# A change to a kernel

A Trainium2 kernel in Tile. Each change is traced through the code before it is run; then its result is given, and at the end why.

## The inputs

From the reference program:

~~~python
D_MODEL = 1024
BATCH = 1
SEQ = 512
DEPTH = 2
HEAD_DIM = 64
FOX_HEADS = 8
NSA_HEADS = 8
NSA_KV_GROUPS = 2
NSA_GROUP_SIZE = NSA_HEADS // NSA_KV_GROUPS
CMP_BLOCK = 32
CMP_STRIDE = 16
SLC_BLOCK = 64
N_SELECT = 16
WINDOW = 512
Q_BLOCK = 128
POOL_WINDOWS = (2, 4, 8, 16)
POOL_GROUP = D_MODEL // len(POOL_WINDOWS)
FFN_HIDDEN = -(-8 * D_MODEL // (3 * 256)) * 256
RMS_EPS = 1e-6
NEG_INF = -1e30
BIG = 1e30
N_EVEN = (DEPTH + 1) // 2
N_ODD = DEPTH // 2
MIX_WIDTH = (FOX_HEADS + NSA_HEADS) * HEAD_DIM
KV_DIM = NSA_KV_GROUPS * HEAD_DIM
IN_SIZES = (FOX_HEADS * HEAD_DIM, FOX_HEADS * HEAD_DIM, FOX_HEADS * HEAD_DIM, FOX_HEADS,
            NSA_HEADS * HEAD_DIM, KV_DIM, KV_DIM, KV_DIM, KV_DIM, KV_DIM, KV_DIM, 3 * NSA_HEADS)
IN_COLS = sum(IN_SIZES)
kernel_name = "fox_nsa_pool_hybrid_trunk"
_drawn_inputs = setup_inputs
def setup_inputs(seed: int = 0) -> dict:
    key = jax.random.key(seed)
    ks = jax.random.split(key, 13)
    f32 = jnp.float32
    dh = HEAD_DIM
    x = jax.random.normal(ks[0], (BATCH, SEQ, D_MODEL), f32)
    norm_g = 1.0 + 0.05 * jax.random.normal(ks[1], (DEPTH, 4, D_MODEL), f32)
    attn_w_in = jax.random.normal(ks[2], (N_EVEN, D_MODEL, IN_COLS), f32) * D_MODEL ** -0.5
    fox_b_f = jax.random.uniform(ks[3], (N_EVEN, FOX_HEADS), f32, 1.0, 4.0)
    nsa_cmp_pe = 0.1 * jax.random.normal(ks[4], (N_EVEN, 2, CMP_BLOCK, dh), f32)
    nsa_cmp_w1 = jax.random.normal(ks[5], (N_EVEN, 2, CMP_BLOCK * dh, dh), f32) * (CMP_BLOCK * dh) ** -0.5
    nsa_cmp_w2 = jax.random.normal(ks[6], (N_EVEN, 2, dh, dh), f32) * dh ** -0.5
    attn_w_out = jax.random.normal(ks[7], (N_EVEN, MIX_WIDTH, D_MODEL), f32) * MIX_WIDTH ** -0.5
    pool_w = jax.random.normal(ks[8], (N_ODD, len(POOL_WINDOWS), POOL_GROUP, POOL_GROUP), f32) * POOL_GROUP ** -0.5
    pool_scale = 1.0 + 0.1 * jax.random.normal(ks[9], (N_ODD, D_MODEL), f32)
    ffn_w_gate = jax.random.normal(ks[10], (DEPTH, D_MODEL, FFN_HIDDEN), f32) * D_MODEL ** -0.5
    ffn_w_up = jax.random.normal(ks[11], (DEPTH, D_MODEL, FFN_HIDDEN), f32) * D_MODEL ** -0.5
    ffn_w_down = jax.random.normal(ks[12], (DEPTH, FFN_HIDDEN, D_MODEL), f32) * FFN_HIDDEN ** -0.5
    return {"x": x, "norm_g": norm_g, "attn_w_in": attn_w_in, "fox_b_f": fox_b_f,
            "nsa_cmp_pe": nsa_cmp_pe, "nsa_cmp_w1": nsa_cmp_w1, "nsa_cmp_w2": nsa_cmp_w2,
            "attn_w_out": attn_w_out, "pool_w": pool_w, "pool_scale": pool_scale,
            "ffn_w_gate": ffn_w_gate, "ffn_w_up": ffn_w_up, "ffn_w_down": ffn_w_down}
def setup_inputs(seed=0):
    import zlib
    import numpy as np
    out = dict(_drawn_inputs(seed))
    spreads = {}
    factors = {}
    for name, (base, spread) in spreads.items():
        noise = np.random.default_rng([zlib.crc32(name.encode()), seed]).standard_normal(out[name].shape)
        drawn = base * np.exp(spread * noise) if base else spread * noise
        out[name] = __import__('jax').numpy.asarray(drawn.astype(out[name].dtype))
    for name, factor in factors.items():
        out[name] = (out[name] * factor).astype(out[name].dtype)
    return out
~~~

## The kernel

This version passes the check below. Parts that the changes do not touch are left out, as marked.

~~~python
from contextlib import ExitStack
import concourse.bass as bass
from concourse import mybir
from concourse._compat import with_exitstack
F32 = mybir.dt.float32
F32R = mybir.dt.float32r
BF16 = mybir.dt.bfloat16
AF = mybir.ActivationFunctionType
ALU = mybir.AluOpType
AX = mybir.AxisListType
P = 128
S = 512
D = 1024
KC = D // P
NT = S // P
DH = 64
FH = 2816
NF = FH // P
NCB = 31
EPS = 1e-6
NEG = -1e30
GELU_C = 1.5957691216057308
ORDER = (
    "N0 C1 K1 N1 C0 K0 V N3 N2 P0 H10 F0 Q1 H21 Q3 H11 H00 P1 H40 H61 H41 Q0 H01 H71 H50 H51 H20 H60 H70 "
    "H30 F1 H31 X20 X70 X60 X71 X61 X30 X00 X11 X10 Q2 X01 X21 X41 X31 X51 X50 X40 "
)
CFG = dict(
    order=ORDER,
    norm='vggvgvvg',
    wlo0='g',
    wlo1='ggv',
    ng=31,
    no=8,
    xe=4,
    pt=4,
    w=14,
    wr=11,
    jk=2,
    psb=(2, 2, 2, 2),
    early=('kc', 'vc'),
    hpe=50,
    hpw=0,
    wloe='g',
    dma0='01ab23',
    une='vvv',
    hup='v',
    ung='aaav',
    vlo='vvvv',
    wrest='k',
    hpa=200,
    sadd='v',
    mul='v',
    slo='v',
    tr1='W0 T0 T1 N0 W1 N1 T2 N2 R0 T3 W2 A0 A1 N3 R1 Z A2',
    eg=1,
    fin='pp',
    plo='vvv',
    lead=0,
    tr2='W0 T0 T1 E0 T2 E1 B0 T3 E2 E3 W1 B1 M0 M1 F0 F1 B2 M2 B3 R0 M3 A0 F2 F3 R1 Z A1',
    ptags=(('psO', 'psA'), ('psO', 'psS')),
)
OFF = {}
_o = 0
for _n, _s in (("fq", 512), ("fk", 512), ("fv", 512), ("ff", 8), ("nq", 512), ("kc", 128), ("vc", 128),
               ("ks", 128), ("vs", 128), ("kw", 128), ("vw", 128), ("ng", 24)):
    OFF[_n] = _o
    _o += _s
C_ID = 0
C_NSA = C_ID + P
C_FOX = C_NSA + S
C_CB = C_FOX + S
C_CM = C_CB + P
C_END = C_CM + P
def constants():
    import numpy as np
    p = np.arange(P)[:, None]
    x = np.arange(S)[None, :]
    d = x - 384 - p
    i = np.arange(4)[None, :, None]
    n = np.arange(32)[None, None, :]
    t = 128 * i + p[:, :, None]
    end = 16 * n + 31
    ok = (t >= end) & (n < NCB)
    parts = [
        np.eye(P),
        np.where(d <= 0, 8.0 * d, NEG),
        np.where(d <= 0, 0.0, NEG),
        np.where(ok, 8.0 * (end - t), NEG).reshape(P, P),
        ok.astype(np.float32).reshape(P, P),
    ]
    cst = np.concatenate(parts, axis=1).astype(np.float32)
    s = np.arange(P)[:, None]
    c = np.arange(P)[None, :]
    eye = np.eye(P)
    bands = []
    for w in (2, 4, 8, 16):
        diag = ((s <= c) & (s > c - w)) / float(w) - eye
        nxt = (s > c + P - w) / float(w)
        first = (((s <= c) & (s > c - w)) / np.minimum(c + 1, w)).astype(np.float32) - eye
        bands += [diag, nxt, first]
    return cst, np.concatenate(bands, axis=1).astype(np.float32)
@with_exitstack
def trunk(ctx: ExitStack, tc, x, norm_g, w_in, b_f, cmp_pe, cmp_w1, cmp_w2, w_out,
          pool_w, pool_scale, w_gate, w_up, w_down, cst_d, bands_d, out):
    nc = tc.nc
    PS = bass.MemoryType.PSUM
    cp = ctx.enter_context(tc.tile_pool(name="cp", bufs=1))
    sb = ctx.enter_context(tc.tile_pool(name="sb", bufs=1))
    ps = ctx.enter_context(tc.tile_pool(name="ps", bufs=2, space=PS))
    names = {}
    def nm(s):
        names[s] = names.get(s, 0) + 1
        return f"{s}_{names[s]}"
    def T(shape, tag, bufs, dt=F32, label=None):
        return sb.tile(shape, dt, tag=tag, bufs=bufs, name=nm(label or tag))
    psb = dict(zip(("psA", "psS", "psT", "psO"), CFG["psb"]))
    def G(shape, dt=F32, label="g"):
        return T(shape, "g", CFG["ng"], dt, label)
    def O(shape, dt=F32, label="o"):
        return T(shape, "o", CFG["no"], dt, label)
    def C(shape, dt=F32, label="c"):
        return T(shape, "c", 4, dt, label)
    def JK(label, n=S, dt=F32):
        return T([P, n], "jk", CFG["jk"], dt, label)
    def XE(shape, dt=F32, label="xe"):
        return T(shape, "xe", CFG["xe"], dt, label)
    def PT(shape, dt=F32, label="pt"):
        return T(shape, "pt", CFG["pt"], dt, label)
    def SC():
        return T([P, S], "sc", 2, F32, "sc")
    def SM(shape, label="sm"):
        return T(shape, "sm", 16, F32, label)
    def BANK(tag, shape=(P, S)):
        return ps.tile(list(shape), F32, tag=tag, bufs=psb[tag], name=nm(tag))
    def r32(ap):
        return ap.bitcast(F32)
    def move(dst, src):
        nc.sync.dma_start(r32(dst), r32(src))
    def cols(w, c0, n, k0=0, nk=KC):
        return w[k0 * P:(k0 + nk) * P, c0:c0 + n].rearrange("(k p) f -> p k f", p=P)
    def load_raw(src, shape):
        n, w = shape[1:]
        m = max(1, min(n, 512 // w))
        raws = []
        for a in range(0, n, m):
            raw = T([P, m, w], "wr", CFG["wr"])
            nc.sync.dma_start(raw, src[:, a:a + m, :])
            raws.append(raw)
        return raws
    cst = cp.tile([P, C_END], F32, name="cst")
    ident = cst[:, C_ID:C_ID + P]
    strip_nsa = cst[:, C_NSA:C_NSA + S]
    strip_fox = cst[:, C_FOX:C_FOX + S]
    cb = cst[:, C_CB:C_CB + P].rearrange("p (i n) -> p i n", i=4)
    cmask = cst[:, C_CM:C_CM + P].rearrange("p (i n) -> p i n", i=4)
    nc.scalar.dma_start(ident, cst_d[:, C_ID:C_ID + P])
    gn = XE([64, P], label="gn")
    nc.scalar.dma_start(gn, norm_g.rearrange("l i (k p) -> (l i k) p", p=P))
    xs = []
    early_raw = []
    for step in CFG["dma0"]:
        if step in "0123":
            xt = PT([P, D], label="x")
            nc.sync.dma_start(xt, x[0, int(step) * P:(int(step) + 1) * P, :])
            xs.append(xt)
        else:
            early_raw.append(load_raw(cols(w_in[0], OFF[CFG["early"]["ab".index(step)]], P), [P, KC, P]))
    trash = cp.tile([P, D], BF16, name="trash")
    mhalf = cp.tile([P, 1], F32, name="mhalf")
    nc.gpsimd.memset(mhalf, -0.5)
    gT = cp.tile([P, 64], F32, name="gT")
    pg = BANK("psA")
    nc.tensor.transpose(pg[:, 0:64], gn, ident[0:64, 0:64])
    nc.scalar.activation(gT, pg[:, 0:64], AF.Copy)
    peTs = cp.tile([P, 64], F32, name="peTs")
    bft = cp.tile([8, 1], F32, name="bft")
    def late_constants():
        nc.sync.dma_start(cst[:, C_NSA:], cst_d[:, C_NSA:])
        nc.sync.dma_start(bft, b_f.rearrange("a h -> h a"))
        pe2 = XE([64, P], label="pe2")
        for r in range(2):
            nc.sync.dma_start(pe2[:, r * DH:(r + 1) * DH], cmp_pe[0].rearrange("j l d -> (j l) d"))
        pp = BANK("psA")
        nc.tensor.transpose(pp[:, 0:64], pe2, ident[0:64, 0:64])
        nc.scalar.activation(peTs, pp[:, 0:64], AF.Copy)
    def split(dst_hi, dst_lo, src):
        nc.scalar.activation(dst_hi, src, AF.Copy)
        nc.vector.tensor_sub(dst_lo, src, r32(dst_hi))
    def WQ(shape, label):
        return T(shape, "wq", CFG["w"], F32R, label)
    def WQ2(shape):
        return WQ(shape, "wh"), WQ(shape, "wl")
    def load_w(src, shape, alloc=None):
        return split_w(load_raw(src, shape), alloc)
    count = {}
    def choose(key):
        pat = phase.get(key) or CFG[key]
        count[key] = count.get(key, -1) + 1
        return pat[count[key] % len(pat)]
    def next_engine(key):
        return nc.vector if choose(key) == "v" else nc.gpsimd
    def conv(hi, lo, src, key="wlo"):
        with tc.high_priority(CFG["hpw"]):
            nc.scalar.activation(hi, src, AF.Copy)
            next_engine(key).tensor_tensor(lo, src, r32(hi), op=ALU.subtract)
    def split_w(raws, alloc=None):
        his, los = [], []
        for raw in raws:
            shape = [P, raw.shape[1], raw.shape[2]]
            hi, lo = (alloc or WQ2)(shape)
            conv(hi, lo, raw)
            his += [hi[:, k, :] for k in range(shape[1])]
            los += [lo[:, k, :] for k in range(shape[1])]
        return his, los
    def pair_g(shape):
        return G(shape, F32R, "fwh"), G(shape, F32R, "fwl")
    phase = {"wlo": CFG["wloe"]}
    ncount = [0]
    def scale_rows(e, s1, s2):
        k = CFG["norm"][ncount[0] % len(CFG["norm"])]
        ncount[0] += 1
        if s2 is None:
            if k == "a":
                nc.scalar.activation(e, e, AF.Copy, scale=s1)
            else:
                (nc.vector if k == "v" else nc.gpsimd).tensor_scalar(e, e, s1, None, op0=ALU.mult)
        else:
            (nc.vector if k == "v" else nc.gpsimd).tensor_scalar(e, e, s1, s2, op0=ALU.mult, op1=ALU.mult)
    def rstd_of(ssq):
        ms = SM([P, 1], "ms")
        if ssq.shape[1] == 2:
            nc.vector.tensor_scalar(ms, ssq[:, 0:1], EPS, ssq[:, 1:2], op0=ALU.add, op1=ALU.add)
        else:
            nc.vector.tensor_scalar(ms, ssq, EPS, None, op0=ALU.add)
        rs = SM([P, 1], "rs")
        nc.gpsimd.tensor_tensor(rs, ms, mhalf, op=ALU.pow)
        return rs
    def row_rstd(src):
        ssq = SM([P, 1], "ssq")
        nc.scalar.activation(trash, src, AF.Square, scale=1.0 / 32, accum_out=ssq)
        return rstd_of(ssq)
    def norm_row(h_t, g_bc=None):
        un = XE([P, D], label="un")
        halves = [slice(a * S, (a + 1) * S) for a in range(2)]
        rs = row_rstd(h_t)
        for a, cs in enumerate(halves):
            if g_bc is None:
                next_engine("une").tensor_scalar(un[:, cs], h_t[:, cs], rs, None, op0=ALU.mult)
            elif choose("ung") == "v":
                nc.vector.scalar_tensor_tensor(un[:, cs], h_t[:, cs], rs, g_bc[a], op0=ALU.mult, op1=ALU.mult)
            else:
                nc.gpsimd.tensor_tensor(un[:, cs], h_t[:, cs], g_bc[a], op=ALU.mult)
                nc.scalar.activation(un[:, cs], un[:, cs], AF.Copy, scale=rs)
        return un
    def alloc_u():
        return T([P, KC, S], "uh", 1, F32R), T([P, KC, S], "ul", 1, F32R)
# ... lines 257 to 261 left out
        hi, lo = dst
# ... lines 263 to 270 left out
    def alloc_u():
        return T([P, KC, S], "uh", 1, F32R), T([P, KC, S], "ul", 1, F32R)
    def transpose_half(u, uns, half, gcol=None, tags=("psT",), first=0):
        cs = slice(half * 256, (half + 1) * 256)
        for k2 in range(first, KC // 2):
            ks = slice(2 * k2, 2 * k2 + 2)
            transpose_pair((u[0][:, ks, cs], u[1][:, ks, cs]), uns, (2 * k2, 2 * k2 + 1), tags[k2 % len(tags)], gcol)
    def three(psum, wh, wl, ah, al, first, last):
        nc.tensor.matmul(psum, wh, ah, start=first, stop=False)
        nc.tensor.matmul(psum, wh, al, start=False, stop=False)
        nc.tensor.matmul(psum, wl, ah, start=False, stop=last)
    def proj_T(tag, w, u, cs=slice(0, S)):
        wh, wl = w
        uh, ul = u
        pa = BANK(tag)
        for k in range(KC):
            three(pa[:, 0:cs.stop - cs.start], wh[k], wl[k], uh[:, k, cs], ul[:, k, cs], k == 0, k == KC - 1)
        return pa
# ... lines 289 to 291 left out
    uh, ul = u
    uns = [norm_row(xs[t]) for t in range(2)]
    pre = {}
    def early_half(half):
        for n_, w_ in zip(CFG["early"], early):
            if half == 0:
                pre[n_] = BANK("psO")
            cs = slice(half * 256, half * 256 + 256)
            for k in range(KC):
                three(pre[n_][:, cs], w_[0][k], w_[1][k], uh[:, k, cs], ul[:, k, cs], k == 0, k == KC - 1)
# ... lines 302 to 308 left out
    def proj0(name, c=0):
        if c == 0 and name in pre:
            return pre[name]
        return proj_T("psA", load_w(cols(w0, OFF[name] + c * P, P), [P, KC, P]), u)
    env = {}
    kcs = cp.tile([P, 2, 2, 32], F32R, name="kcs")
    kcA, kcB = kcs[:, :, 0, :], kcs[:, :, 1, :]
    nc.gpsimd.memset(r32(kcs), 0.0)
    def compress(j, name):
        peT = peTs[:, j * 32:(j + 1) * 32]
        w1 = [G([P, 8, DH], label="w1") for _ in range(2)]
        for a in range(2):
            nc.sync.dma_start(w1[a], cmp_w1[0, j, a * 1024:(a + 1) * 1024].rearrange("(l p) u -> p l u", p=P))
        w2 = cp.tile([DH, DH], F32, name=f"w2_{j}")
        nc.sync.dma_start(w2, cmp_w2[0, j])
        pa = proj0(name)
        BL = [G([P, 8, 2, NCB], label="BL") for _ in range(2)]
# ... lines 326 to 337 left out
        hx = cp.tile([DH, 64], F32, name=f"hx{j}")
        nc.vector.tensor_copy(hx[:, 0:62], ph[0:DH, 0:62])
        a = cp.tile([DH, 64], F32, name=f"ga{j}")
# ... lines 341 to 354 left out
        else:
# ... lines 356 to 359 left out
            tmp = cp.tile([32, 2, P], F32R, name="vct")
# ... lines 361 to 387 left out
    def nsa_q(c):
        pa = proj0("nq", c)
        with tc.high_priority(CFG["hpe"]):
            for b in range(2):
                qt = G([P, S], F32R, label="nq")
                sc = 2.0 ** (2 * c + b + 1)
                q = slice(b * DH, (b + 1) * DH)
                o = slice((1 - b) * DH, (2 - b) * DH)
                nc.scalar.activation(qt[q], pa[q, :], AF.Copy, scale=sc)
                nc.vector.scalar_tensor_tensor(qt[o], pa[q, :], sc, r32(qt[q]), op0=ALU.mult, op1=ALU.subtract)
                nq[2 * c + b] = qt
    def fox_qk(c):
        pq = proj0("fq", c)
        pk = proj0("fk", c)
        with tc.high_priority(CFG["hpe"]):
            for b in range(2):
# ... lines 404 to 418 left out
                fx[h] = ((qA, kA), (qB[0:DH + 4], kB[0:DH + 4]))
    def v_load(pieces, groups, alloc):
        ws = []
        width = sum(n for _, n in pieces)
# ... lines 423 to 439 left out
        return ws
    def v_proj(ws, width, put):
        per = 512 // width
        for tp in range(NT // per):
# ... lines 444 to 455 left out
    def nsa_values():
        gt = cp.tile([P, NT, 32], F32, name="gates")
        def put(t, src):
            put_nsa(t, src[:, 0:256].rearrange("p (e d) -> p e d", d=DH))
            nc.scalar.activation(gt[:, t, :], src[:, 256:288], AF.Copy)
        pieces = [(OFF["vs"], P), (OFF["vw"], P), (OFF["ng"], 24), (OFF["ff"], 8)]
        v_proj(v_load(pieces, (3, 3, 2), lambda g_, shape, label: (PT if g_ < 2 else XE)(shape, F32R, label)), 288, put)
        zf = cp.tile([P, NT, 8], F32, name="zf")
# ... lines 464 to 482 left out
    def softmax_unit(half, passes, strip, scale, gate):
        E = XE([P, 1024], label="E")
# ... lines 485 to 490 left out
        for n_, i in enumerate(its):
            N = P * (i + 1)
# ... lines 493 to 501 left out
        for n_, i in enumerate(its):
# ... lines 503 to 513 left out
        for n_, i in enumerate(its):
            N = P * (i + 1)
            e = E[:, offs[i]:offs[i] + N]
            scale_rows(e, ri[:, n_:n_ + 1], None)
        hi = PT([P, 1024], F32R, label="ph")
        lo = PT([P, 1024], F32R, label="pl")
        def blk(i, j):
            return E[:, offs[i] + j * P:offs[i] + (j + 1) * P]
# ... lines 522 to 537 left out
    def pv_list(half, unit, vfn):
        res = []
        hi, lo = unit
        c = 0
        nk = 2 if half == 0 else 4
        for j in range(nk):
            last = j == nk - 1
            w = P if last else 256
            for p_ in (hi, lo):
                res.append((vfn(j), p_[:, c:c + w], 256 - w, w))
            c += w
        return res
    def pv(groups):
        po = BANK("psO")
        mm = [m for g in groups for m in g]
        for n_, (v, p_, c, w) in enumerate(mm):
            nc.tensor.matmul(po[:, c:c + w], v, p_, start=n_ == 0, stop=n_ == len(mm) - 1, skip_group_check=True)
        return po
    OT = [None] * 8
# ... lines 557 to 562 left out
        cs = slice(half * 256, (half + 1) * 256)
# ... lines 564 to 572 left out
    def put_nsa(t, src):
        for br in range(2):
            d = G([P, 2, 192], F32R, label="vn")
            vn[br].append(d)
            o = src[:, 2 * br:2 * br + 2, :]
            nc.scalar.activation(d[:, :, 0:DH], o, AF.Copy)
            nc.vector.tensor_sub(d[:, :, DH:P], o, r32(d[:, :, 0:DH]))
            nc.scalar.activation(d[:, :, P:192], r32(d[:, :, 0:DH]), AF.Copy)
    nq = {}
    pct = {}
    def cmp_probs(g):
        X = T([P, 4, 4, 32], "jk", CFG["jk"], F32, "Xc")
# ... lines 585 to 609 left out
        PcT = [C([P, S], F32R, label="PcT") for _ in range(2)]
        split(PcT[0], PcT[1], pt)
        return PcT
    def nsa_head(h, half):
        g, r = h // 4, h % 4
        PcT, VC = pct[g], env["VC"][g]
        q = nq[h]
        sc = 2.0 ** -(h + 1)
        us = softmax_unit(half, [(q, k_) for k_ in kst["ks"][g]], strip_nsa, sc, 3 * h + 1)
        uw = softmax_unit(half, [(q, k_) for k_ in kst["kw"][g]], strip_nsa, sc, 3 * h + 2)
        cg = [(VC[:, r, :], PcT[a][:, half * 256:(half + 1) * 256], 0, 256) for a in range(2)]
        e = slice(0, P) if h % 2 == 0 else slice(DH, 192)
        po = pv([cg] + [pv_list(half, un_, lambda j: vn[br][j][:, g, e]) for br, un_ in enumerate((us, uw))])
        finish(po, 8 + h, half)
    vo = [[], []]
    def fox_head(h, half):
        uf = softmax_unit(half, fx[h], strip_fox, 1.0, None)
        po = pv([pv_list(half, uf, lambda j: vo[h // 4][j][:, h % 4, :])])
        finish(po, h, half)
    fx = {}
    def fv_part(a):
        def put(t, src):
            vt = G([P, 4, P], F32R, label="vo")
            vo[a].append(vt)
            for b in range(2):
                d = vt[:, b:4:2, :]
                o = src[:, b:4:2, :]
                hi, lo = (slice(0, DH), slice(DH, P)) if b == 0 else (slice(DH, P), slice(0, DH))
                nc.scalar.activation(d[:, :, hi], o, AF.Copy)
                nc.vector.tensor_sub(d[:, :, lo], o, r32(d[:, :, hi]))
        v_proj(v_load([(OFF["fv"] + a * 256, 256)], (4, 4), None), 256,
               lambda t, src: put(t, src.rearrange("p (e d) -> p e d", d=DH)))
    steps = {
        "C": lambda j: compress(j, ("kc", "vc")[j]),
        "K": lambda j: kst.__setitem__(("ks", "kw")[j], key_stack(("ks", "kw")[j])),
        "V": nsa_values,
        "N": nsa_q,
        "P": lambda j: pct.__setitem__(j, cmp_probs(j)),
        "F": fv_part,
        "Q": fox_qk,
        "H": nsa_head,
        "X": fox_head,
    }
    for step in CFG["order"].split():
        if step[0] in "HXP":
            with tc.high_priority(CFG["hpa"]):
                steps[step[0]](*(int(c) for c in step[1:]))
        else:
            steps[step[0]](*(int(c) for c in step[1:]))
    def split_heads(o_):
        hi, lo = (G([P, S], F32R, label=n_) for n_ in ("oh", "ol"))
        split(hi, lo, o_)
        return hi, lo
    def load_h():
        hs = []
        for t in range(NT):
            xt = PT([P, D], label="h")
            nc.sync.dma_start(xt, x[0, t * P:(t + 1) * P, :])
            hs.append(xt)
        return hs
    def bcast(row, label, where=None):
        res = []
        for a in range(2):
            t_ = (where or G)([P, S], F32, label)
            nc.sync.dma_start(t_, row[a * S:(a + 1) * S].partition_broadcast(P))
            res.append(t_)
        return res
    def down(get, nchunk, w, res):
        banks, acts = {}, {}
        def mm(o, c, k, t, wt, first, last):
            wh, wl = wt
            tok = slice(t * P, (t + 1) * P)
            nc.tensor.matmul(o, acts[c][0][:, tok], wh[k], start=first, stop=False)
            nc.tensor.matmul(o, acts[c][0][:, tok], wl[k], start=False, stop=False)
            nc.tensor.matmul(o, acts[c][1][:, tok], wh[k], start=False, stop=last)
        def src(c2, n):
            return w[c2 * 256:(c2 + 1) * 256, n * S:(n + 1) * S].rearrange("(k p) f -> p k f", p=P)
        for n in range(2):
            for t in range(NT):
                banks[t, n] = BANK(["psT", "psO", "psT", "psO"][t] if n == 0 else ["psA", "psS", "psA", "psS"][t])
            ntail = 0 if n == 0 else 8
            for c2 in range((nchunk - ntail) // 2):
                wt = load_w(src(c2, n), [P, 2, S])
                for k in range(2):
                    c = 2 * c2 + k
                    if n == 0:
                        acts[c] = get(c)
                    for t in range(NT):
                        mm(banks[t, n], c, k, t, wt, c == 0, c == nchunk - 1)
        wts = []
        for i in range(4):
            c2 = (nchunk - 8) // 2 + i
            wts.append(load_w(src(c2, 1), [P, 2, S], res(i)))
        def tail(t):
            for i in range(4):
                for k in range(2):
                    c = nchunk - 8 + 2 * i + k
                    mm(banks[t, 1], c, k, t, wts[i], c == 0, c == nchunk - 1)
            return [banks[t, 0], banks[t, 1]]
        return tail
    def post_norm(t, bk, hs, g_bc, store=False):
        sq = SM([P, 2], "sq2")
        for n in range(2):
            nc.scalar.activation(trash[:, 0:S], bk[n], AF.Square, scale=1.0 / 32, accum_out=sq[:, n:n + 1])
        rs = rstd_of(sq)
        junk = [JK("mq") for _ in range(2)]
        for n in range(2):
            nc.vector.tensor_tensor(junk[n], bk[n], g_bc[n], op=ALU.mult)
        for n in range(2):
            cs = slice(n * S, (n + 1) * S)
            if choose("hup") == "v":
                nc.vector.scalar_tensor_tensor(hs[t][:, cs], junk[n], rs, hs[t][:, cs], op0=ALU.mult, op1=ALU.add)
            else:
                nc.scalar.activation(junk[n], junk[n], AF.Copy, scale=rs)
                nc.gpsimd.tensor_tensor(hs[t][:, cs], junk[n], hs[t][:, cs], op=ALU.add)
            if store:
                (nc.sync, nc.scalar)[n].dma_start(out[0, t * P:(t + 1) * P, cs], hs[t][:, cs])
    def RAW(f):
        return (C if f < 4 else O if f < 12 else G)([P, S], F32, "act")
    class Ffn:
        def __init__(self, layer, hs, where):
            self.layer, self.hs = layer, hs
            self.u = alloc_u()
            self.uns = []
            self.acts = {}
            self.ws = {}
            self.g = bcast(norm_g[layer, 2], "g2", where)
        def weights(self, p):
            self.ws[p] = [load_w(cols(w_[self.layer], 2 * p * P, P), [P, KC, P], pair_g if p < CFG["eg"] else None)
                          for w_ in (w_gate, w_up)]
        def feed(self, t):
            self.uns.append(norm_row(self.hs[t], self.g))
        def turn(self, half):
            transpose_half(self.u, self.uns[2 * half:2 * half + 2], half, first=2 * half)
        def front(self, p):
            a = [RAW(2 * p), RAW(2 * p + 1)]
            self.acts[2 * p], self.acts[2 * p + 1] = a
            for i, tag in enumerate(("psA", "psS")):
                bank = BANK(tag)
                wh, wl = self.ws[p][i]
                for j in range(2):
                    for k in range(4):
                        c = 4 * j + k
                        three(bank[:, j * 256:(j + 1) * 256], wh[c], wl[c], self.u[0][:, c, 0:256], self.u[1][:, c, 0:256],
                              k == 0, k == 3)
                nc.scalar.activation(a[i][:, 256:], bank[:, 0:256], AF.Copy)
                nc.vector.tensor_add(a[i][:, 0:256], bank[:, 256:], a[i][:, 256:])
            nc.scalar.activation(a[0][:, 0:256], a[0][:, 0:256], AF.Silu)
            next_engine("mul").tensor_tensor(a[0][:, 0:256], a[0][:, 0:256], a[1][:, 0:256], op=ALU.mult)
        def combine(self):
            lo_, hi_ = slice(0, S), slice(S, D)
            ts = [[], [], [], []]
            for j in range(2):
                a, b = self.uns[j], self.uns[2 + j]
                t1, t2, t3, t4 = (G([P, S], label="tt") for _ in range(4))
                for o, x0, x1 in ((t1, b[:, lo_], a[:, lo_]), (t3, b[:, hi_], b[:, lo_]),
                                  (t2, b[:, hi_], t1), (t4, a[:, hi_], t2)):
                    next_engine("sadd").tensor_tensor(o, x0, x1, op=ALU.subtract)
                for m, t_ in enumerate((t1, t2, t3, t4)):
                    ts[m].append(t_)
            self.T = {}
            for n_, m in enumerate((0, 2, 3, 1)):
                his, los = [], []
                for k2 in range(2):
                    hi, lo = (G([P, 2, 256], F32R, label=l_) for l_ in ("th", "tl"))
                    transpose_pair((hi, lo), ts[m], (2 * k2, 2 * k2 + 1), "psT")
                    his += [hi[:, k, :] for k in range(2)]
                    los += [lo[:, k, :] for k in range(2)]
                self.T[m + 1] = (his, los)
        def block(self, j, t):
            return [[u_[:, 4 * j + k, t * 256:(t + 1) * 256] for k in range(4)] for u_ in self.u]
        def pair_weights(self, w_, p):
            def block(r, j):
                return load_raw(cols(w_, (2 * p + r) * P, P, 4 * j, 4), [P, 4, P])[0]
            a11, a21, a22, a12 = block(0, 0), block(1, 0), block(1, 1), block(0, 1)
            W = {}
            def put(name, src):
                hi, lo = WQ2([P, 4, P])
                conv(hi, lo, src, "slo")
                W[name] = ([hi[:, k, :] for k in range(4)], [lo[:, k, :] for k in range(4)])
            def comb(o, x0, x1, op):
                with tc.high_priority(CFG["hpw"]):
                    next_engine("sadd").tensor_tensor(o, x0, x1, op=op)
            s3 = JK("s3").rearrange("p (k c) -> p k c", k=4)
            if p not in self.ws:
                put("11", a11)
            comb(s3, a11, a21, ALU.subtract)
            comb(a21, a21, a22, ALU.add)
            comb(a11, a21, a11, ALU.subtract)
            put("s2", a11)
            yield W
            put("s3", s3)
            put("s1", a21)
            if p not in self.ws:
                put("12", a12)
            comb(a12, a12, a11, ALU.subtract)
            yield W
            put("22", a22)
            put("s4", a12)
            yield W
        def run(self):
            rest = [p for p in range(NF // 2) if p not in self.ws]
            pairs = [p for i in range(NF // 2) for l_ in ((sorted(self.ws), rest) if CFG["lead"] else (rest, sorted(self.ws))) for p in l_[i:i + 1]]
            todo = [(p, w_[self.layer]) for p in pairs for w_ in (w_gate, w_up)]
            B11, B21, B22 = self.block(0, 0), self.block(1, 0), self.block(1, 1)
            T = self.T
            def prod(o, w, b, start):
                for k in range(4):
                    wh, wl, bh, bl = w[0][k], w[1][k], b[0][k], b[1][k]
                    nc.tensor.matmul(o, wh, bh, start=start and k == 0, stop=False, skip_group_check=True)
                    nc.tensor.matmul(o, wh, bl, start=False, stop=False, skip_group_check=True)
                    nc.tensor.matmul(o, wl, bh, start=False, stop=k == 3, skip_group_check=True)
            def begin(W, p, i):
                pre = self.acts[2 * p + i] if p in self.ws else None
                m = {"pre": pre, "W": W, "a": BANK("psA"), "c": BANK("psS"), "x": XE([P, 4, 256], label="comb")}
                m["p1"], m["p6"], m["p5"], m["p7"] = m["a"][:, 0:256], m["a"][:, 256:], m["c"][:, 0:256], m["c"][:, 256:]
                if pre is None:
                    prod(m["p1"], W["11"], B11, True)
                    nc.scalar.activation(m["x"][:, 0, :], m["p1"], AF.Copy)
                prod(m["p6"], W["s2"], T[2], pre is not None)
                return m
            def middle(m):
                W, x_ = m["W"], m["x"]
                prod(m["p7"], W["s3"], T[3], True)
                prod(m["p5"], W["s1"], T[1], False)
                nc.vector.tensor_add(x_[:, 0, :], m["p6"], x_[:, 0, :] if m["pre"] is None else m["pre"][:, 256:])
                nc.vector.tensor_add(x_[:, 3, :], m["p7"], x_[:, 0, :])
                nc.vector.tensor_add(x_[:, 3, :], m["p5"], x_[:, 3, :])
                if m["pre"] is None:
                    prod(m["p1"], W["12"], B21, False)
            def end(m):
                x_ = m["x"]
                prod(m["p7"], m["W"]["22"], T[4], False)
                prod(m["p5"], m["W"]["s4"], B22, False)
                nc.vector.tensor_tensor(x_[:, 1:3, :], m["c"].rearrange("p (a b) -> p a b", a=2),
                                        x_[:, 0:1, :].to_broadcast([P, 2, 256]), op=ALU.add)
            def gate_done(m):
                x_ = m["x"]
                if m["pre"] is None:
                    nc.scalar.activation(x_[:, 0, :], m["p1"], AF.Silu)
                nc.scalar.activation(x_[:, 1:, :], x_[:, 1:, :], AF.Silu)
            def up_done(p, g, m):
                xg, xu = g["x"], m["x"]
                if m["pre"] is None:
                    self.acts[2 * p], self.acts[2 * p + 1] = RAW(2 * p), RAW(2 * p + 1)
                    nc.vector.tensor_mul(self.acts[2 * p][:, 0:256], m["p1"], xg[:, 0, :])
                next_engine("mul").tensor_tensor(self.acts[2 * p][:, 256:], xg[:, 1, :], xu[:, 1, :], op=ALU.mult)
                next_engine("mul").tensor_tensor(self.acts[2 * p + 1].rearrange("p (a b) -> p a b", a=2), xg[:, 2:, :], xu[:, 2:, :], op=ALU.mult)
            def finish_(i):
                end(ms[i])
                if i % 2 == 0:
                    gate_done(ms[i])
                else:
                    up_done(todo[i][0], ms[i - 1], ms[i])
            gens = [self.pair_weights(w_, p) for p, w_ in todo]
            ws = [next(gens[0])]
            next(gens[0])
            ms = []
            for i in range(len(todo)):
                if i + 1 < len(todo):
                    ws.append(next(gens[i + 1]))
                next(gens[i])
                if i + 1 < len(todo):
                    next(gens[i + 1])
                ms.append(begin(ws[i], todo[i][0], i % 2))
                if i:
                    finish_(i - 1)
                middle(ms[i])
            finish_(len(todo) - 1)
            wres = T_([P, 8, S], "uh", 1, F32R, "wrh"), T_([P, 8, S], "ul", 1, F32R, "wrl")
            pos = []
            def take(shape):
                pos.append(0)
                k = len(pos) - 1
                return tuple(w_[:, k:k + 1, :] for w_ in wres)
            def get(c):
                if c >= 20:
                    t_ = XE([P, 2, S], F32R, label="asp")
                    hi, lo = t_[:, 0, :], t_[:, 1, :]
                else:
                    f = G if c < 10 or c >= 16 else O if c < 14 else C
                    hi, lo = (f([P, S], F32R, label=n_) for n_ in ("ah", "al"))
                split(hi, lo, self.acts[c])
                return hi, lo
            return down(get, NF, w_down[self.layer], lambda i: take)
    T_ = T
    phase["wlo"] = CFG["wlo1"]
    hs = load_h()
    g_bc = bcast(norm_g[0, 1], "gbc")
    f0 = Ffn(0, hs, G)
    rc = [0]
    def res0(shape):
        rc[0] += 1
        f = O if rc[0] <= 4 else C if rc[0] <= 6 else G
        return tuple(f(shape, F32R, label=n_) for n_ in ("rwh", "rwl"))
    tail = down(lambda c: split_heads(OT[c]), 8, w_out[0], lambda i: res0)
    if CFG.get("stop"):
        for t in range(NT):
            post_norm(t, tail(t), hs, g_bc, store=True)
        return
    bk = {}
    def post_feed(t):
        post_norm(t, bk[t], hs, g_bc)
        f0.feed(t)
    steps = {
        "T": lambda t: bk.__setitem__(t, tail(t)),
        "W": f0.weights,
        "N": post_feed,
        "R": f0.turn,
        "A": f0.front,
        "Z": f0.combine,
    }
    for step in CFG["tr1"].split():
        steps[step[0]](*(int(c) for c in step[1:]))
    class Pool:
        def __init__(self):
            self.v = []
            self.p = []
        def prepare(self):
            b_all = [G([P, 4, P], F32R, label="band") for _ in range(4)]
            for i in range(4):
                raw = XE([P, 3, P], label="braw")
                nc.sync.dma_start(raw, bands_d[:, i * 384:(i + 1) * 384].rearrange("p (b c) -> p b c", b=3))
                nc.scalar.activation(b_all[i][:, 0:3, :], raw, AF.Copy)
                nc.vector.tensor_sub(b_all[i][:, 3, :], raw[:, 2, :], r32(b_all[i][:, 2, :]))
            self.bands = b_all
            sc_bc = bcast(pool_scale[0], "scbc")
            self.w = []
            for a in range(2):
                raws = load_raw(pool_w[0, 2 * a:2 * a + 2].rearrange("g (k p) d -> p (g k) d", p=P), [P, 4, 256])
                for c in range(4):
                    g = 32 + 4 * a + c
                    cs = slice((c // 2) * 256, (c // 2) * 256 + 256)
                    r_ = raws[c // 2][:, c % 2, :]
                    nc.vector.scalar_tensor_tensor(r_, r_, gT[:, g:g + 1], sc_bc[a][:, cs], op0=ALU.mult, op1=ALU.mult)
                self.w.append(split_w(raws, pair_g))
            self.g3 = bcast(norm_g[0, 3], "gbc")
            self.g1 = bcast(norm_g[1, 1], "gbc")
        def enter(self, t, bk):
# ... lines 949 to 951 left out
            for a in range(2):
                vh, vl = G([P, S], F32R, label="vh"), G([P, S], F32R, label="vl")
                h_ = hs[t][:, a * S:(a + 1) * S]
                nc.scalar.activation(vh, h_, AF.Copy, scale=rs)
                if choose("vlo") == "v":
                    nc.vector.scalar_tensor_tensor(vl, h_, rs, r32(vh), op0=ALU.mult, op1=ALU.subtract)
                else:
                    v_ = JK("v")
                    nc.scalar.activation(v_, h_, AF.Copy, scale=rs)
                    nc.gpsimd.tensor_tensor(vl, v_, r32(vh), op=ALU.subtract)
                vs_.append((vh, vl))
            self.v.append(vs_)
        def band(self, t):
            pp = []
            for a in range(2):
                ph, pl = O([P, 4, P], F32R, label="ph"), O([P, 4, P], F32R, label="pl")
                vh, vl = self.v[t][a]
                pt = BANK(CFG["ptags"][0][a])
                for b in range(4):
                    bd = self.bands[(4 * a + b) // 2]
                    cs = slice(b * P, (b + 1) * P)
                    if t == 0:
                        seq = [(vh, 2), (vl, 2), (vh, 3)]
                    else:
                        oh, ol = self.v[t - 1][a]
                        seq = [(vh, 0), (vl, 0), (oh, 1), (ol, 1)]
                    for n_, (v_, b_) in enumerate(seq):
                        nc.tensor.matmul(pt[:, b * P:(b + 1) * P], v_[:, cs], bd[:, b_, :],
                                         start=n_ == 0, stop=n_ == len(seq) - 1)
                split(ph, pl, pt.rearrange("p (k c) -> p k c", k=4))
                pp.append((ph, pl))
            self.p.append(pp)
        def mix(self, t):
            bo = []
            for a in range(2):
                o = BANK(CFG["ptags"][1][a])
                wh, wl = self.w[a]
                ph, pl = self.p[t][a]
                for e in range(2):
                    oo = o[:, e * 256:(e + 1) * 256]
                    for k in range(2):
                        c = w_i = 2 * e + k
                        nc.tensor.matmul(oo, ph[:, c, :], wh[w_i], start=k == 0, stop=False)
                        nc.tensor.matmul(oo, ph[:, c, :], wl[w_i], start=False, stop=False)
                        nc.tensor.matmul(oo, pl[:, c, :], wh[w_i], start=False, stop=k == 1)
                bo.append(o)
            post_norm(t, bo, hs, self.g1)
    pool = Pool()
    tail = f0.run()
    pool.prepare()
    f1 = Ffn(1, hs, G)
    bk = {}
    steps = {
        "T": lambda t: bk.__setitem__(t, tail(t)),
        "E": lambda t: pool.enter(t, bk[t]),
        "B": pool.band,
        "M": pool.mix,
# ... lines 1009 to 1013 left out
    }
    for step in CFG["tr2"].split():
        steps[step[0]](*(int(c) for c in step[1:]))
    tail = f1.run()
    g_last = bcast(norm_g[1, 3], "gbc")
    for t in range(NT):
        post_norm(t, tail(t), hs, g_last, store=True)
_INS = ["x", "norm_g", "attn_w_in", "fox_b_f", "nsa_cmp_pe", "nsa_cmp_w1", "nsa_cmp_w2", "attn_w_out",
        "pool_w", "pool_scale", "ffn_w_gate", "ffn_w_up", "ffn_w_down"]
def kernel(**inputs):
# ... lines 1024 to 1029 left out
    def add(name, a):
        arrays[f"in_{name}_dram"] = a
        args.append(nc.dram_tensor(f"in_{name}_dram", a.shape, mybir.dt.from_np(a.dtype), kind="ExternalInput").ap())
# ... lines 1033 to 1037 left out
    args.append(nc.dram_tensor("out_0_dram", (1, S, D), F32, kind="ExternalOutput").ap())
# ... lines 1039 to 1043 left out
~~~

## The check

Each version is built for the chip and then run in the instruction-level simulator with its race detector on. The run must end, and the outputs must be finite and agree with the reference within bounds. A version can fail by a data race, a semaphore race, a deadlock, NaN or inf, wrong values, a read of memory that it has not written, or a refusal by the build. The simulator fills memory that was never written with NaN and refuses most reads of bytes that still belong to an earlier tile. Tile gives a tile its slot at its first write; tiles of one tag take their slots in the order in which the code first writes them, while other ready work may be reordered; a deadlock over slots is found when the kernel is built. The race detector takes semaphore waits and drains, with what follows from them, as order. Queue order serves between TensorE's matmuls and transposes, except in the row-tile case below; on another engine it does not order a compute instruction's write after an earlier compute instruction's read, whatever the distance. It also counts as data races, when nothing orders them, two engines on one PSUM bank and 32-partition quadrant, reads included; two matmuls from different row tiles of one tiling mode into one bank and quadrant; and two Pool instructions in which different Q7 cores both read or both write the same 16 partitions, the cores being counted from each operand's start partition. A wait on an engine's compute instruction covers its earlier compute instructions. Most reads of SBUF or PSUM bytes last written under another tensor's name are refused, padding included.

## Change 1, to the kernel above

~~~diff
--- before.py
+++ after.py
@@ -35,7 +35,9 @@
     pt=4,
     w=14,
     wr=11,
-    jk=2,
+    jk=3,
+    nres=3,
+    npre=9,
     psb=(2, 2, 2, 2),
     early=('kc', 'vc'),
     hpe=50,
@@ -57,7 +59,7 @@
     plo='vvv',
     lead=0,
     tr2='W0 T0 T1 E0 T2 E1 B0 T3 E2 E3 W1 B1 M0 M1 F0 F1 B2 M2 B3 R0 M3 A0 F2 F3 R1 Z A1',
-    ptags=(('psO', 'psA'), ('psO', 'psS')),
+    ptags=(('psO', 'psS'), ('psO', 'psA')),
 )
 OFF = {}
 _o = 0
@@ -127,7 +129,7 @@
     def PT(shape, dt=F32, label="pt"):
         return T(shape, "pt", CFG["pt"], dt, label)
     def SC():
-        return T([P, S], "sc", 2, F32, "sc")
+        return JK("sc")
     def SM(shape, label="sm"):
         return T(shape, "sm", 16, F32, label)
     def BANK(tag, shape=(P, S)):
@@ -733,6 +735,7 @@
             self.uns = []
             self.acts = {}
             self.ws = {}
+            self.S = {}
             self.g = bcast(norm_g[layer, 2], "g2", where)
         def weights(self, p):
             self.ws[p] = [load_w(cols(w_[self.layer], 2 * p * P, P), [P, KC, P], pair_g if p < CFG["eg"] else None)
@@ -861,6 +864,8 @@
                     gate_done(ms[i])
                 else:
                     up_done(todo[i][0], ms[i - 1], ms[i])
+                    if pairs.index(todo[i][0]) < CFG["npre"]:
+                        self.act_sums(todo[i][0], pairs.index(todo[i][0]))
             gens = [self.pair_weights(w_, p) for p, w_ in todo]
             ws = [next(gens[0])]
             next(gens[0])
@@ -876,22 +881,117 @@
                     finish_(i - 1)
                 middle(ms[i])
             finish_(len(todo) - 1)
-            wres = T_([P, 8, S], "uh", 1, F32R, "wrh"), T_([P, 8, S], "ul", 1, F32R, "wrl")
-            pos = []
-            def take(shape):
-                pos.append(0)
-                k = len(pos) - 1
-                return tuple(w_[:, k:k + 1, :] for w_ in wres)
-            def get(c):
-                if c >= 20:
-                    t_ = XE([P, 2, S], F32R, label="asp")
-                    hi, lo = t_[:, 0, :], t_[:, 1, :]
+            return self.down(pairs)
+        def act_sums(self, p, i):
+            e, o = self.acts[2 * p], self.acts[2 * p + 1]
+            a11, a21, a22 = e[:, 0:256], e[:, 256:], o[:, 256:]
+            if i < 4:
+                s1, s3 = (r32(u_[:, i, 256:]) for u_ in self.u)
+            else:
+                t_ = G([P, S], label="as")
+                s1, s3 = t_[:, 0:256], t_[:, 256:]
+            nc.vector.tensor_add(s1, a21, a22)
+            nc.vector.tensor_sub(s3, a11, a21)
+            nc.vector.tensor_sub(a21, s1, a11)
+            self.S[p] = (s1, s3)
+        def down(self, pairs):
+            w = w_down[self.layer]
+            C11, U, C21, C12 = ([BANK(tag) for _ in range(2)] for tag in ("psO", "psT", "psA", "psS"))
+            def raw(p, k, n):
+                c = 2 * p + k
+                return load_raw(w[c * P:(c + 1) * P, n * S:(n + 1) * S].rearrange("(k p) f -> p k f", p=P), [P, 1, S])[0][:, 0, :]
+            def put(src, alloc=None):
+                hi, lo = alloc() if alloc else WQ2([P, S])
+                conv(hi, lo, src, "slo")
+                return hi, lo
+            def sub(o, x0, x1):
+                nc.vector.tensor_tensor(o, x0, x1, op=ALU.subtract)
+            def prod(o, a, b, j, first=False, last=False):
+                (ah, al), (bh, bl) = a, b
+                ah, al = ah[:, j * P:(j + 1) * P], al[:, j * P:(j + 1) * P]
+                nc.tensor.matmul(o[j], ah, bh, start=first, stop=False, skip_group_check=True)
+                nc.tensor.matmul(o[j], ah, bl, start=False, stop=False, skip_group_check=True)
+                nc.tensor.matmul(o[j], al, bh, start=False, stop=last, skip_group_check=True)
+            t2s = {}
+            for i, p in enumerate(pairs):
+                if p not in self.S:
+                    self.act_sums(p, i)
+                s1, s3 = self.S[p]
+                b11, b12, b22 = raw(p, 0, 0), raw(p, 0, 1), raw(p, 1, 1)
+                t1, t2s[p] = JK("t1"), G([P, S], label="t2")
+                e_ = XE([P, 2, S], F32R, label="ae")
+                s_ = XE([P, 2, S], F32R, label="as")
+                conv(e_[:, 0, :], e_[:, 1, :], self.acts[2 * p], "slo")
+                w11 = put(b11)
+                sub(t1, b12, b11)
+                sub(t2s[p], b22, t1)
+                w2 = put(t2s[p])
+                sub(b12, b22, b12)
+                for h_, x_ in enumerate((s1, s3)):
+                    cs = slice(h_ * 256, (h_ + 1) * 256)
+                    conv(s_[:, 0, cs], s_[:, 1, cs], x_, "slo")
+                w3 = put(b12)
+                w1 = put(t1)
+                ends = i == 0, i == len(pairs) - 1
+                for o, a, c0, b in ((C11, e_, 0, w11), (U, e_, 256, w2), (C21, s_, 256, w3), (C12, s_, 0, w1)):
+                    for j in range(2):
+                        prod(o, (a[:, 0, c0:c0 + 256], a[:, 1, c0:c0 + 256]), b, j, *ends)
+            u2, c22 = [], []
+            for j in range(2):
+                x_ = G([P, S], label="u2")
+                nc.scalar.activation(x_, C11[j], AF.Copy)
+                nc.vector.tensor_add(x_, U[j], x_)
+                y_ = G([P, S], label="c22")
+                nc.vector.tensor_add(y_, C21[j], x_)
+                nc.vector.tensor_add(y_, C12[j], y_)
+                u2.append(x_)
+                c22.append(y_)
+            def second(p, keep):
+                b21, b22 = raw(p, 1, 0), raw(p, 1, 1)
+                e, o = self.acts[2 * p], self.acts[2 * p + 1]
+                alloc = res_alloc if keep else None
+                o_ = XE([P, 2, S], F32R, label="ao") if not keep else G2()
+                s_ = G([P, 2, 256], F32R, label="s4")
+                w21 = put(b21, alloc)
+                if keep:
+                    oh, ol = o_
                 else:
-                    f = G if c < 10 or c >= 16 else O if c < 14 else C
-                    hi, lo = (f([P, S], F32R, label=n_) for n_ in ("ah", "al"))
-                split(hi, lo, self.acts[c])
-                return hi, lo
-            return down(get, NF, w_down[self.layer], lambda i: take)
+                    oh, ol = o_[:, 0, :], o_[:, 1, :]
+                conv(oh, ol, o, "slo")
+                sub(t2s[p], b21, t2s[p])
+                w4 = put(t2s[p], alloc)
+                sub(e[:, 256:], o[:, 0:256], e[:, 256:])
+                conv(s_[:, 0, :], s_[:, 1, :], e[:, 256:], "slo")
+                w22 = put(b22, alloc)
+                a12, a22 = ((oh[:, c0:c0 + 256], ol[:, c0:c0 + 256]) for c0 in (0, 256))
+                return (C11, a12, w21), (C21, a22, w4), (C12, (s_[:, 0, :], s_[:, 1, :]), w22)
+            def G2():
+                return tuple(G([P, S], F32R, label="aor") for _ in range(2))
+            wres = []
+            def res_alloc():
+                if not wres:
+                    for tag in ("uh", "ul"):
+                        t_ = T([P, 8, S], tag, 1, F32R, "wres")
+                        wres.extend(t_[:, k, :] for k in range(8))
+                    wres.append(None)
+                if wres[0] is None:
+                    return tuple(O([P, S], F32R, label="wro") for _ in range(2))
+                return wres.pop(0), wres.pop(0)
+            R = CFG["nres"]
+            for p in pairs[:-R]:
+                for o, a, b in second(p, False):
+                    for j in range(2):
+                        prod(o, a, b, j)
+            held = [second(p, True) for p in pairs[-R:]]
+            def tail(t):
+                j = t % 2
+                for i, (p2, p4, p3) in enumerate(held):
+                    for x in ((p4,) if t >= 2 else (p2, p3)):
+                        prod(x[0], x[1], x[2], j, False, i == R - 1)
+                y_ = G([P, S], label="c")
+                nc.vector.tensor_add(y_, (C12 if t < 2 else C21)[j], u2[j])
+                return [C11[j], y_] if t < 2 else [y_, c22[j]]
+            return tail
     T_ = T
     phase["wlo"] = CFG["wlo1"]
     hs = load_h()
~~~

### Trace

1. Hunks, in order.
 - `CFG`: `jk` 2→3; new `nres=3` and `npre=9`. Tag "jk" gains a 2 KiB slot.
 - `ptags`: band now uses psO and psS; mix uses psO and psA.
 - `SC()` returns `JK("sc")`: tag "sc" (2 slots) disappears and its users share "jk".
 - `Ffn.__init__`: new dict `self.S`.
 - `finish_`: calls `act_sums` for the first 9 pairs; touches the acts, `self.u`, tag "g".
 - End of `run`: the call to the outer `down` becomes `self.down(pairs)`, a seven-product scheme over 8 banks (C11 psO, U psT, C21 psA, C12 psS), with tags wr, wq, xe, g, jk, o, uh, ul.

2. "jk"/"sc": together they held 4 slots and now hold 3, so SBUF shrinks by 2 KiB per partition. `softmax_unit` is partly left out, so its use of `SC` is not traced. Inside the new `down` one `t1` is live per pair, read by two subtracts and the conv in `w1 = put(t1)`; nothing there needs a second.

3. `act_sums` algebra. `e=[a11|a21]` and `o=[a12|a22]`, with tokens in columns. `s1=a21+a22`, `s3=a11-a21`, then a21's place receives `s1-a11` = s2. All three are on VectorE and Tile orders the overlaps. Weights: t1=b12-b11, t2=b22-t1, and b12 becomes b22-b12=t3.
 First pass: C11=a11·b11, U=s2·t2, C21=s3·t3, C12=s1·t1. Then u2=C11+U and c22=C21+u2+C12.
 Second pass: C11+=a12·b21, C21+=a22·(b21-t2), C12+=(a12-s2)·b22. The tail adds u2 to C12 or C21. These are the Winograd identities, the sign of the fourth product being folded into b21-t2. Values agree.

4. Does `self.u[:, i, 256:]`, i<4, hold something still needed? `run` reads `block(0,0)`, `block(1,0)`, `block(1,1)`: chunks 0–3 only in columns 0:256. `turn(1)` has `first=2`, so it fills chunks 4–7 only. The quarter is free; `act_sums` writes it before the conv reads it.

5. PSUM. All eight banks are taken by the four pairs; `begin` used only psA and psS, whose last readers precede. U is released after u2, giving psT back to the transposes. Each bank sees `start` once (i==0), and the second pass continues with start=False on the same columns. The PSUM page of the Trainium skill says such matmuls add where the bit is set, which the first pass did.
 In `tr2`, B0 needs psO (C11[0], read in E0) and psS (C12[0], read by tail(0)). M0 needs psA, read by tail(2). No cycle among banks.

6. Resident weights: `wres` gives 16 rows, 8 hi/lo pairs; three held pairs need 9, and the ninth meets the `None` entry and takes two "o" slots. Their act tiles (f 4..11) belong to pairs 2..5, none in `pairs[-3:]`=8,9,10, so those slots are released by then. f1's `u` is written only at R0, after T3. Clear.

7. Tag "g" (31 slots) in f0's `run`. `self.T` is 4×2×2=16. Acts f 12..21 are 10. `act_sums` for i=4..8 adds 5. The sum is 31 at the end of `run`, and T is released by the last products before the first t2. It just fits.
 First pass, last trip: 10 acts, 11 t2, the last `as`: about 22. u2 and c22 add 4. Second pass: s4, and for held pairs `aor` 2 + s4 1, giving 9 at the end while acts and t2 drain. Fits.

8. Tag "g" from `pool.prepare()` on. Held: 9. u2 and c22: 4, because `y_` in tail(2) and tail(3) reads u2 and post_norm 2 and 3 read c22. Prepare: bands 4; `sc_bc` 2 (released after the scaling); `self.w`: per a, `load_raw` makes 2 raws and `pair_g` 2 tiles each, so 8 in all; g3 2; g1 2. `Ffn(1, hs, G)`: its g 2. That is 9+4+4+8+2+2+2=31.
 Then W0. With p=0 < `eg`=1 it uses `pair_g`: 2 weights × 2 raws × 2 = 8 more. The "W" entry is among the left-out lines of the second `steps`, but the first dict gives `f0.weights` and the printed method fixes the tag.
 Does W0 block? The tail matmuls need no "g" slot, and TensorE can run all of T0..T3, releasing the 9 held tiles. W0 then takes 8: 22+8=30.

9. Continue in first-write order: y_0, y_1, E0's vh/vl, y_2, E1's, y_3. y_0 takes slot 31; post_norm(0) needs only "jk" and "sm", so it runs and releases it. y_1 does likewise with post_norm(1). Back at 30: bands 4, w 8, g3 2, g1 2, f1.g 2, fw 8, u2 2, c22 2.
 E0 for a=0: `vh, vl = G(...), G(...)`. vh takes slot 31. vl needs a 32nd, while vh must stay, since vl reads it and `band` reads both.

10. Can any of the 30 be released without that vl? u2 waits on y_2 and y_3, whose first writes come after E0's vl. c22 waits on post_norm(2), which reads y_2 too. g3 is read by `post_norm` for t=2 and 3, also needing y_2. Bands need vl through `band(0)`. w and g1 need `mix`. f1.g needs `feed` after `mix`. fw needs `front(0)`, which needs f1's u. Each path returns to vl: a cycle.

11. Does the same count condemn the passing code? There u2, c22 and y do not exist, so the base is 26 and E0 reaches 30. E1's first tile makes 31. post_norm(2) and (3) then need no "g" tile and can run ahead, freeing g3; `band(1)` for a=0 frees v[0][0], and so on. It clears with 31, so the four new long-lived tiles, together with y_2 sitting behind E0, remove the escape. Lines 949–951 of `enter` are left out; at best they add no "g" tile, and that does not help.

12. Weighing. The algebra, banks, u reuse and SBUF total close. The slot cycle on "g" does not depend on the schedule, given first writes in code order, and it misses by one slot (32 against 31). It is found when the build allocates slots, before any run. The forecast is a deadlock over slots of tag "g" at E0 in `tr2`; the remaining doubt is that one-slot margin and the left-out `steps` lines.

Verdict before the run: it deadlocks (chance of passing: 21 in 100).

### Result

The version deadlocked.

~~~text
DeadlockException: Deadlock detected!
Tile wr_243_9360 (needed by I-9361, InstDMACopy from kernel.py::149) is waiting for a slot of tag 'wr' of pool 'sb' (bufs=11); all of that tag's slots are held by wr_232_9213, wr_233_9215, wr_234_9217, wr_235_9219, wr_236_9246, wr_237_9248, wr_238_9250, wr_239_9252, wr_240_9354, wr_241_9356, wr_242_9358.
Tile vl_1_8475 (needed by I-8477, InstTensorScalarPtr from kernel.py::1057) is waiting for a slot of tag 'g' of pool 'sb' (bufs=31); all of that tag's slots are held by band_1_8321, band_2_8322, band_3_8323, band_4_8324, c22_1_7915, c22_2_7921, fwh_10_8399, fwh_11_8407, fwh_12_8411, fwh_5_8353, fwh_6_8357, fwh_7_8369, fwh_8_8373, fwh_9_8395, fwl_10_8400, fwl_11_8408, fwl_12_8412, fwl_5_8354, fwl_6_8358, fwl_7_8370, fwl_8_8374, fwl_9_8396, g2_3_8387, g2_4_8389, gbc_3_8377, gbc_4_8379, gbc_5_8381, gbc_6_8383, u2_1_7912, u2_2_7918, vh_1_8474.
If the tiles on a line above must be live at the same time, raise bufs= for their tag or give some of them another tag.
  line 1139, in kernel: with _tile.TileContext(nc, schedule_with_timeline_sim=True) as tc:
~~~

## Trying a fix

Steps 8 to 10 found this. The second line's 31 holders on 'g' are step 9's thirty plus vh_1_8474, and vl_1_8475 is the next tile. The 'wr' line, wr_243_9360 behind wr_232_9213 to wr_242_9358, is later weight loading, likely queued behind it. Both u2 and c22, and every y_, must leave 'g': y_3 is first written behind E1.

~~~diff
--- before.py
+++ after.py
@@ -939,8 +939,8 @@
             u2, c22 = [], []
             for j in range(2):
-                x_ = G([P, S], label="u2")
+                x_ = T([P, S], "wq", CFG["w"], F32, "u2")
                 nc.scalar.activation(x_, C11[j], AF.Copy)
                 nc.vector.tensor_add(x_, U[j], x_)
-                y_ = G([P, S], label="c22")
+                y_ = T([P, S], "wq", CFG["w"], F32, "c22")
                 nc.vector.tensor_add(y_, C21[j], x_)
                 nc.vector.tensor_add(y_, C12[j], y_)
@@ -989,5 +989,5 @@
                     for x in ((p4,) if t >= 2 else (p2, p3)):
                         prod(x[0], x[1], x[2], j, False, i == R - 1)
-                y_ = G([P, S], label="c")
+                y_ = T([P, S], "wq", CFG["w"], F32, "c")
                 nc.vector.tensor_add(y_, (C12 if t < 2 else C21)[j], u2[j])
                 return [C11[j], y_] if t < 2 else [y_, c22[j]]
~~~

Tag 'g' returns to 26 before E0, the passing count, and post_norm for t=2 and 3 can again run ahead and free g3. Tag 'wq' has 14 slots: u2 and c22 take 4, each second-pass pair 6, and the four y_ precede W1's 8. Held weights are not in 'wq', so no cycle shows, and SBUF does not grow. The risk is a race or wrong values that the build failure hid. Chance of passing: 71 in 100.

The patched version was refused by the build.

~~~text
DOES NOT COMPILE: [INTERNAL_ERROR] [NCC_INLA001] Unhandled exception with message: === BIR verification failed ===
Reason: Instruction output is consumed by FP32r matmult I-4126 but is not rounded to FP32r
Instruction: I-4768
Opcode: TensorTensor
Instruction Source: (TensorTensor: I-4768)Source Kernel "kernel:"File "kernel.py",line 893
Output index: 0
Argument AP:
Access Pattern: [[4096,128],[1,256]]
Offset: 256
Memory Location: {uh_2_3618}@SB<0,97088>(128x16384)#Internal DebugInfo: <uh_2_3618||[128, 8, 512]>
[cut]
~~~

### A second try, on top of the first

The first fault is gone: no slot deadlock is reported, and the build now reaches a check that it hid. The message, cut at its end, names I-4768, a TensorTensor into uh_2_3618 at offset 256 with 256 elements: s1 for i=0. act_sums writes it through r32(u_[:, i, 256:]) as F32, while matmuls read that tile as float32r, so every such writer must round. s3 in ul, and i=1 to 3, repeat the slip. Rounding s1 and s3 would cost their low bits before conv splits them, so they need a plain F32 tile: the G tile of the else branch. With npre=9 that makes 9 early tiles beside 16 of self.T and 10 acts, 35 against 31. npre=5 makes 31; the first pass computes the rest, each released by its conv.

~~~diff
--- before.py
+++ after.py
@@ -38,5 +38,5 @@
     jk=3,
     nres=3,
-    npre=9,
+    npre=5,
     psb=(2, 2, 2, 2),
     early=('kc', 'vc'),
@@ -886,9 +886,6 @@
             e, o = self.acts[2 * p], self.acts[2 * p + 1]
             a11, a21, a22 = e[:, 0:256], e[:, 256:], o[:, 256:]
-            if i < 4:
-                s1, s3 = (r32(u_[:, i, 256:]) for u_ in self.u)
-            else:
-                t_ = G([P, S], label="as")
-                s1, s3 = t_[:, 0:256], t_[:, 256:]
+            t_ = G([P, S], label="as")
+            s1, s3 = t_[:, 0:256], t_[:, 256:]
             nc.vector.tensor_add(s1, a21, a22)
             nc.vector.tensor_sub(s3, a11, a21)
~~~

No unrounded result lands in uh or ul any more; the arithmetic results in the other split tiles are written as F32R. Tag 'g' peaks at 16+10+5=31, the count that the first build already passed in run; in the first pass, 10 acts, up to 11 t2 and the current sums stay below it. SBUF does not change. What remains is that no version has yet run, so a race or wrong values may still show, though the algebra and banks close. Chance of passing: 77 in 100.

The patched version passed the check.

The run confirms the patch, which was not run on a chip and cures both faults for the check; `npre=5` was not tested alone. The sums of the pairs at places 5 to 8 lose their early computation, and those at places 0 to 3 no longer use the free quarter of `u`. The first try's count for 'g' rests, like the trace's, on the left-out start of `enter` and the left-out "W" entry.

"Both u2 and c22, and every y_, must leave 'g'" is false: moving `y_2` and `y_3` would do by the count. "each second-pass pair 6" omits the three held pairs, which take none. "every such writer must round" is too wide: `memset(r32(kcs), 0.0)` passes. "no version has yet run" overlooks the kernel before the change.

## Why change 1 failed

Two rules decide the case. The first is under "The check": a slot is given at first write, in code order within a tag. In `tr2`, T2 and T3 come after E0, so a `y_` in "g" queues behind E0's tiles, while the tiles that it would release hold their slots. In the earlier passing kernel no `u2`, `c22` or `y_` stood in "g", and `post_norm` for t=2 and 3 could run ahead.

The second rule comes from the build's second message: a TensorTensor result may not go unrounded into a tile that float32r matmuls read. The refusal goes by the tile. The matmuls read columns 0:256 of chunks 0 to 3, and `s1` lay in columns 256 and up, yet it was refused. Before the change the arithmetic results in `uh` and `ul` were, as far as is printed, written as `F32R`; the bitcast through `r32` in `act_sums` brought in the exception.

On a chip. The build stops while the instructions are being ordered, so no program exists and nothing reaches a chip.

The trace in hindsight. Steps 8 to 10 decided the first fault, and the message's 31 holders match their list.

Step 12 is false in "it misses by one slot (32 against 31)": `vl_1` is only the second of E0's four tiles, so E0 needs 34, and the `y_` of T2 a 35th. The 32 is merely the first tile that cannot be placed. Step 12 is also false in that the "u reuse" closes. Step 4 rightly found the quarter unread, but did not ask in which dtype `act_sums` writes it; the build refused that write once the deadlock was gone.

Step 2 is wrong, without consequence, that `t1` is "read by two subtracts and the conv": `sub(t1, b12, b11)` writes it, and only `sub(t2s[p], b22, t1)` and the conv of `put(t1)` read it.

The result settles the doubt about W0: its eight `fwh`/`fwl` tiles are among the holders. Steps 9 and 10 leaned on the left-out start of `enter`, and step 8 on the left-out "W" entry. The trace foresaw neither the `wr` line nor the second fault. The patched version passed with the algebra and the bank plan unchanged.

To carry over. When a change adds long-lived tiles to a shared tag, list the holders at each first write in code order, and check whether the tile whose write would release them is itself first written, in that tag, after the one that must wait. Count the whole group about to be allocated, not only the first tile that fails. When a change borrows a free part of a tile, check the dtype of the write against the tile's matmul readers too, not only whether the part is free.
